# A change to a kernel

A Trainium2 kernel in Tile. Each change is traced through the code before it is run; then its result is given, and at the end why.

## The inputs

From the reference program:

~~~python
D_MODEL = 2048
BATCH = 1
SEQ = 256
DEPTH = 2
CHUNK = 64
Q_BLOCK = 128
N_A_LAYERS = DEPTH // 2
N_B_LAYERS = DEPTH - N_A_LAYERS
HEAD_DIM = 128
DIFF_HEADS = D_MODEL // (2 * HEAD_DIM)
DIFF_VDIM = 2 * HEAD_DIM
FOX_HEADS = D_MODEL // HEAD_DIM
D_FF = 4 * D_MODEL
REL_BUCKETS = 32
REL_MAX_DIST = 128
NORM_EPS = 1e-6
SUBLN_EPS = 1e-5
NEG = -1e30
kernel_name = "yoco_diffattn_fox_hybrid"
_drawn_inputs = setup_inputs
def setup_inputs(seed: int = 0) -> dict:
    key = jax.random.key(seed)
    ks = jax.random.split(key, 24)
    D = D_MODEL
    nrm = jax.random.normal
    f32 = jnp.float32
    return {
        "x": nrm(ks[0], (BATCH, SEQ, D), f32),
        "rel_bias_table": 0.5 * nrm(ks[1], (REL_BUCKETS, DIFF_HEADS), f32),
        "attn_norm_g": 1.0 + 0.02 * nrm(ks[2], (DEPTH, D), f32),
        "mlp_norm_g": 1.0 + 0.02 * nrm(ks[3], (DEPTH, D), f32),
        "w_qkv_a": nrm(ks[4], (N_A_LAYERS, D, 3 * D), f32) * D ** -0.5,
        "lam_q1": 0.1 * nrm(ks[5], (N_A_LAYERS, HEAD_DIM), f32),
        "lam_k1": 0.1 * nrm(ks[6], (N_A_LAYERS, HEAD_DIM), f32),
        "lam_q2": 0.1 * nrm(ks[7], (N_A_LAYERS, HEAD_DIM), f32),
        "lam_k2": 0.1 * nrm(ks[8], (N_A_LAYERS, HEAD_DIM), f32),
        "subln_g": 1.0 + 0.02 * nrm(ks[9], (N_A_LAYERS, DIFF_VDIM), f32),
        "w_o_a": nrm(ks[10], (N_A_LAYERS, D, D), f32) * D ** -0.5,
        "kv_norm_g": 1.0 + 0.02 * nrm(ks[11], (D,), f32),
        "w_k_b": nrm(ks[12], (D, D), f32) * D ** -0.5,
        "w_v_b": nrm(ks[13], (D, D), f32) * D ** -0.5,
        "w_f_b": nrm(ks[14], (D, FOX_HEADS), f32) * D ** -0.5,
        "b_f_b": 2.0 + 0.1 * nrm(ks[15], (FOX_HEADS,), f32),
        "w_q_b": nrm(ks[16], (N_B_LAYERS, D, D), f32) * D ** -0.5,
        "w_o_b": nrm(ks[17], (N_B_LAYERS, D, D), f32) * D ** -0.5,
        "w_mlp_in": nrm(ks[18], (DEPTH, D, D_FF), f32) * D ** -0.5,
        "w_mlp_out": nrm(ks[19], (DEPTH, D_FF, D), f32) * D_FF ** -0.5,
        "final_norm_g": 1.0 + 0.02 * nrm(ks[20], (D,), f32),
    }
def setup_inputs(seed=0):
    import zlib
    import numpy as np
    out = dict(_drawn_inputs(seed))
    spreads = {}
    factors = {'subln_g': 3.795, 'kv_norm_g': 8.0, 'b_f_b': 8.0, 'final_norm_g': 2.858}
    for name, (base, spread) in spreads.items():
        noise = np.random.default_rng([zlib.crc32(name.encode()), seed]).standard_normal(out[name].shape)
        drawn = base * np.exp(spread * noise) if base else spread * noise
        out[name] = __import__('jax').numpy.asarray(drawn.astype(out[name].dtype))
    for name, factor in factors.items():
        out[name] = (out[name] * factor).astype(out[name].dtype)
    return out
~~~

## The kernel

This version passes the check below. Parts that the changes do not touch are left out, as marked.

~~~python
import math
from collections import defaultdict
from contextlib import ExitStack
import numpy as np
import concourse.bass as bass
import concourse.tile as tile
from concourse import mybir
from concourse._compat import with_exitstack
F32 = mybir.dt.float32
F32R = mybir.dt.float32r
I32 = mybir.dt.int32
AF = mybir.ActivationFunctionType
ALU = mybir.AluOpType
AX = mybir.AxisListType
PSUM = bass.MemoryType.PSUM
DRAM = bass.MemoryType.DRAM
P = 128
D = 2048
S = 256
HD = 128
FF = 8192
NA = 8
NF = 16
CW = 512
NCH = D // CW
NEG = -1e30
NORM_EPS = 1e-6
SUBLN_EPS = 1e-5
LAMBDA_INIT = 0.8 - 0.6 * math.exp(-0.3 * 0)
SCALE = HD ** -0.5
NREL = 383
LA = 4
NRAW = 4
NSPL = LA + 1
@with_exitstack
def kernel_body(ctx: ExitStack, tc: tile.TileContext, *args):
# ... lines 37 to 41 left out
    sb = ctx.enter_context(tc.tile_pool(name="sb", bufs=1))
    ps = ctx.enter_context(tc.tile_pool(name="ps", bufs=2, space=PSUM))
    dr = ctx.enter_context(tc.tile_pool(name="dr", bufs=1, space=DRAM))
    ctx.enter_context(tc.manual_schedule())
    for tag in [f"x{i}" for i in range(8)] + [f"hx{i}" for i in range(8)]:
        sb.tile([P, 2, 2 * S], F32R, tag=tag, name=tag)
    for _ in range(4):
        sb.tile([P, 2, 2 * S], F32R, tag="oT", bufs=4, name="oT")
    for tag in ("whi", "wlo"):
        for _ in range(NSPL):
            sb.tile([P, 1024], F32R, tag=tag, bufs=NSPL, name=tag)
    ident = sb.tile([P, P], F32, tag="ident", name="ident")
# ... lines 54 to 56 left out
    tri = sb.tile([P, P], F32, tag="tri", name="tri")
# ... lines 58 to 60 left out
    upto = sb.tile([P, S], F32, tag="upto", name="upto")
# ... lines 62 to 65 left out
    h = [sb.tile([P, 2, CW], F32, tag=f"h{c}", name=f"h{c}") for c in range(NCH)]
    def load_x(c):
        nc.sync.dma_start(out=h[c], in_=x2d[:, c * CW:(c + 1) * CW].rearrange("(m p) f -> p m f", p=P))
    warm = sb.tile([P, 1], F32, tag="warm", name="warm")
    nc.vector.memset(warm, 0.0)
    nc.scalar.activation(out=warm, in_=warm, func=AF.Exp)
    G = sb.tile([P, 82], F32, tag="gains", name="gains")
    nc.scalar.dma_start(out=G, in_=gcols)
    xraw = [sb.tile([P, 8, S], F32, tag="tnc", bufs=2, name="xraw") for _ in range(2)]
    def load_xt(k0, k1):
        nc.sync.dma_start(out=xraw[k0 // 8][:, k0 % 8:(k1 - 1) % 8 + 1, :], in_=xt[:, k0:k1, :])
    lamv = sb.tile([P, 4, HD], F32, tag="zs", bufs=2, name="lamv")
    oh = sb.tile([32, NREL], F32, tag="ssb", bufs=2, name="oh")
    tab = sb.tile([32, NA], F32, tag="tab", name="tab")
    wf_raw = sb.tile([P, 16, NF], F32, tag="osb", bufs=2, name="wf_raw")
    bf = sb.tile([P, NF], F32, tag="bf", name="bf")
    wfs = sb.tile([P, 16, 2 * NF], F32R, tag="wfs", name="wfs")
    def load_small():
        nc.sync.dma_start(out=oh, in_=onehot)
        nc.sync.dma_start(out=tab, in_=rel_table)
        for i, a in enumerate((lq1, lk1, lq2, lk2)):
            nc.sync.dma_start(out=lamv[:, i, :], in_=a[0:1, :].broadcast_to([P, HD]))
        nc.sync.dma_start(out=wf_raw, in_=w_f.rearrange("(k p) f -> p k f", p=P))
        nc.sync.dma_start(out=bf, in_=b_f.rearrange("(o f) -> o f", o=1).broadcast_to([P, NF]))
    def scale_gains():
        nc.vector.tensor_scalar(out=G[:, 80:82], in0=G[:, 80:82], scalar1=1.0 - LAMBDA_INIT,
                                scalar2=None, op0=ALU.mult)
    g_attn = [G[:, 0:16], G[:, 16:32]]
    g_mlp = [G[:, 32:48], G[:, 48:64]]
    g_kv = G[:, 64:80]
    g_sub = G[:, 80:82]
    pre, mid, post = (defaultdict(list) for _ in range(3))
    order = []
    class Gran:
        def __init__(self, src, kk):
            self.src, self.kk = src, kk
    class Unit:
        def __init__(self, kind, gs, xs, done):
            self.kind, self.gs, self.xs, self.done = kind, gs, xs, done
            self.nk = sum(g.kk for g in gs)
            self.acc, self.bank, self.start, self.apart = None, None, None, False
        def all(self):
            order.extend((self, i, (0, 1)) for i in range(len(self.gs)))
            return self
    def unit_b(W, r0, nk, c0, xs, done):
        gs = []
        for k in range(0, nk, 2):
            src = W[r0 + k * P:r0 + (k + 2) * P, c0:c0 + CW].rearrange("(k p) c -> p k c", p=P)
            gs.append(Gran(src, 2))
        return Unit("B", gs, xs, done)
    def unit_a(W, c0, xs, done):
        gs = []
        for k in range(0, 16, 4):
            src = W[k * P:(k + 4) * P, c0:c0 + 256].rearrange("(k p) c -> p k c", p=P)
            gs.append(Gran(src, 4))
        return Unit("A", gs, xs, done)
    def load(g):
        g.raw = sb.tile([P, 1024], F32, tag="raw", bufs=NRAW, name="raw")
        nc.sync.dma_start(out=g.raw.rearrange("p (k c) -> p k c", k=g.kk), in_=g.src)
    def split_tiles(g):
        g.hi = sb.tile([P, 1024], F32R, tag="whi", bufs=NSPL, name="whi")
        g.lo = sb.tile([P, 1024], F32R, tag="wlo", bufs=NSPL, name="wlo")
    def split(g):
        split_tiles(g)
        nc.scalar.copy(out=g.hi, in_=g.raw)
    def split_low(g):
        nc.vector.tensor_tensor(out=g.lo, in0=g.raw, in1=g.hi, op=ALU.subtract)
    def mm_b(u, g, k0, ms):
        bank, nk, xs = u.bank, u.nk, u.xs()
        hi = g.hi.rearrange("p (k c) -> p k c", k=2)
        lo = g.lo.rearrange("p (k c) -> p k c", k=2)
        for j in range(2):
            k = k0 + j
            xt = xs[k // 2][:, k % 2, :]
            for m in ms:
                xh, xl = xt[:, m * P:(m + 1) * P], xt[:, S + m * P:S + (m + 1) * P]
                nc.tensor.matmul(bank[m], xh, hi[:, j, :], start=k == 0, stop=False)
                nc.tensor.matmul(bank[m], xh, lo[:, j, :], start=False, stop=False)
                nc.tensor.matmul(bank[m], xl, hi[:, j, :], start=False, stop=k == nk - 1)
    def mm_a(u, i):
        bank, xs = u.bank, u.xs()
        def tiles(i):
            for j in range(4):
                k = 4 * i + j
                for n in range(2):
                    yield k, n, xs[k // 2][:, k % 2, :], slice(j * 256 + n * P, j * 256 + (n + 1) * P)
        def high(i):
            for k, n, xt, w in tiles(i):
                nc.tensor.matmul(bank[n], u.gs[i].hi[:, w], xt, start=k == 0, stop=k == 15)
        def low(i):
            for k, n, xt, w in tiles(i):
                nc.tensor.matmul(bank[n][:, 0:S], u.gs[i].lo[:, w], xt[:, 0:S], start=False, stop=False)
        first, second = (high, low) if i < 2 else (low, high)
        first(i)
        if i % 2:
            second(i - 1)
            second(i)
    def new_x(tag):
        return sb.tile([P, 2, 2 * S], F32R, tag=tag, name=tag)
    def turn(c, tps):
        for b in range(2):
            for j in range(2):
                for m in range(2):
                    f = (2 * b + j) * P
                    nc.tensor.transpose(tps[b][:, (j * 2 + m) * P:(j * 2 + m + 1) * P],
                                        h[c][:, m, f:f + P], ident)
    def split_turned(c, tps, gain, dst, bs=(0, 1)):
        at = [(b, j, 4 * c + 2 * b + j) for b in bs for j in range(2)]
        for b, j, k in at:
            nc.scalar.activation(out=dst[2 * c + b][:, j, 0:S], in_=tps[b][:, j * S:(j + 1) * S],
                                 func=AF.Copy, scale=gain[:, k:k + 1])
        for b, j, k in at:
            nc.vector.scalar_tensor_tensor(out=dst[2 * c + b][:, j, S:2 * S], in0=tps[b][:, j * S:(j + 1) * S],
                                           scalar=gain[:, k:k + 1], in1=dst[2 * c + b][:, j, 0:S],
                                           op0=ALU.mult, op1=ALU.subtract)
    def banks():
        return [ps.tile([P, 512], F32, tag="tp", name="tp") for _ in range(2)]
    def squares(c, stat):
        for m in range(2):
            junk = sb.tile([P, CW], F32, tag="junk", name="junk")
            nc.scalar.activation(out=junk, in_=h[c][:, m, :], func=AF.Square,
                                 accum_out=stat[:, m, c:c + 1])
    def rsqrt(ssum, n, scale, eps, name, bufs=1):
        v = sb.tile([P, n], F32, tag="rs_v", bufs=2, name="rs_v")
        w = sb.tile([P, n], F32, tag="rs_w", bufs=2, name="rs_w")
        t = sb.tile([P, n], F32, tag="rs_t", bufs=2, name="rs_t")
        y = sb.tile([P, n], F32, tag=name, bufs=bufs, name=name)
        nc.vector.tensor_scalar(out=v, in0=ssum, scalar1=scale, scalar2=eps, op0=ALU.mult, op1=ALU.add)
        nc.vector.tensor_scalar(out=y.bitcast(I32), in0=v.bitcast(I32), scalar1=-0.5,
                                scalar2=1597463007.0, op0=ALU.mult, op1=ALU.add)
        nc.vector.tensor_scalar(out=w, in0=v, scalar1=-0.5, scalar2=None, op0=ALU.mult)
        for _ in range(3):
            for i in range(n):
                c = slice(i, i + 1)
                nc.vector.scalar_tensor_tensor(out=t[:, c], in0=y[:, c], scalar=w[:, c], in1=y[:, c],
                                               op0=ALU.mult, op1=ALU.mult)
            for i in range(n):
                c = slice(i, i + 1)
                nc.vector.scalar_tensor_tensor(out=y[:, c], in0=t[:, c], scalar=1.5, in1=y[:, c],
                                               op0=ALU.add, op1=ALU.mult)
        return y
    class Norm:
        def __init__(self):
            self.stat = sb.tile([P, 2, NCH], F32, tag="stat", bufs=2, name="stat")
        def reduce(self):
            ss = sb.tile([P, 2], F32, tag="ss", bufs=2, name="ss")
            nc.vector.tensor_reduce(out=ss, in_=self.stat, op=ALU.add, axis=AX.X)
            self.root(ss)
        def root(self, ss):
            self.rstd = rsqrt(ss, 2, 1.0 / D, NORM_EPS, "rstd", bufs=2)
        def diag(self):
            self.dg = sb.tile([P, 2, P], F32, tag="dg", name="dg")
            for m in range(2):
                nc.vector.tensor_scalar(out=self.dg[:, m, :], in0=ident, scalar1=self.rstd[:, m:m + 1],
                                        scalar2=None, op0=ALU.mult)
        def spread(self):
            self.rp = ps.tile([P, 512], F32, tag="sc", name="rp")
            for m in range(2):
                nc.tensor.matmul(self.rp[:, m * P:(m + 1) * P], ones, self.dg[:, m, :], start=True, stop=True)
        def keep(self, with_scale=False):
            self.R = sb.tile([P, S], F32, tag="R", bufs=2, name="R")
            nc.vector.tensor_copy(out=self.R, in_=self.rp[:, 0:S])
            if with_scale:
                self.Rq = sb.tile([P, S], F32, tag="Rq", name="Rq")
                nc.scalar.mul(out=self.Rq, in_=self.rp[:, 0:S], mul=SCALE)
        def plan(self, s, with_scale=False, lag=1):
            mid[s].append(self.reduce)
            mid[s].append(self.diag)
            post[s + lag].append(self.spread)
            pre[s + lag + 1].append(lambda: self.keep(with_scale))
    def pair_sum(u):
        z1 = sb.tile([P, 2, S], F32, tag="z1", bufs=2, name="z1")
        zs = sb.tile([P, 2, S], F32, tag="zs", bufs=2, name="zs")
        nc.scalar.copy(out=z1, in_=u.acc[:, :, S:2 * S])
        nc.vector.tensor_tensor(out=zs, in0=u.acc[:, :, 0:S], in1=z1, op=ALU.add)
        return zs
    def scaled_qk(u, R, tag):
        zs = pair_sum(u)
        t = sb.tile([P, 2, S], F32, tag=tag, bufs=2, name=tag)
        nc.vector.tensor_tensor(out=t, in0=zs, in1=R.unsqueeze(1).broadcast_to([P, 2, S]), op=ALU.mult)
        return t
    def add_to_h(u, c):
        for m in range(2):
            nc.vector.tensor_tensor(out=h[c][:, m, :], in0=u.bank[m], in1=h[c][:, m, :], op=ALU.add)
    XT = {}
    n0 = Norm()
    XT["x"] = [new_x(f"x{i}") for i in range(8)]
    bias = {}
    def bias_rows():
        bias["p"] = ps.tile([P, 512], F32, tag="sc", name="bp")
        nc.tensor.matmul(bias["p"][0:NA, 0:NREL], tab, oh, start=True, stop=True)
    def bias_out():
        bs = sb.tile([NA, 512], F32, tag="e", bufs=2, name="bs")
        nc.vector.tensor_copy(out=bs[:, 0:NREL], in_=bias["p"][0:NA, 0:NREL])
        F = dr.tile([NA, NREL], F32, tag="F", name="F")
        nc.scalar.dma_start(out=F, in_=bs[:, 0:NREL])
        bias["F"] = F
    def bias_in():
        T = sb.tile([P, NA, S], F32, tag="tnc", bufs=2, name="T")
        F = bias["F"]
        src = bass.AP(F.tensor, F.offset, [[1, P], [NREL, NA], [1, S]])
        nc.scalar.dma_start(out=T, in_=src)
        nc.gpsimd.memset(T[0:64, :, 0:64], NEG)
        bias["T"] = T
    def build_lambda():
        pr = sb.tile([P, 2, HD], F32, tag="z1", bufs=2, name="lpr")
        nc.vector.tensor_tensor(out=pr, in0=lamv[:, 0:4:2, :], in1=lamv[:, 1:4:2, :], op=ALU.mult)
        sm = sb.tile([P, 2], F32, tag="lsm", name="lsm")
        nc.vector.tensor_reduce(out=sm, in_=pr, op=ALU.add, axis=AX.X)
        ex = sb.tile([P, 2], F32, tag="lex", name="lex")
        nc.scalar.activation(out=ex, in_=sm, func=AF.Exp)
        nl = sb.tile([P, 1], F32, tag="nlam", name="nlam")
        nc.vector.tensor_tensor(out=nl, in0=ex[:, 1:2], in1=ex[:, 0:1], op=ALU.subtract)
        nc.vector.tensor_scalar(out=nl, in0=nl, scalar1=-LAMBDA_INIT, scalar2=None, op0=ALU.add)
        bias["nlam"] = nl
    vt = {}
    qk = {}
    oT = {}
    hT = {}
    def v_done(key, norm, lag=1):
        def done(u, e, ms):
            def evac():
                t = sb.tile([P, 2, CW], F32, tag="v", bufs=2, name="v")
                for m in range(2):
                    nc.scalar.activation(out=t[:, m, :], in_=u.bank[m], func=AF.Copy,
                                         scale=norm.rstd[:, m:m + 1])
                vt[key] = t
            pre[e + lag].insert(0, evac)
        return done
    def qk_done(key, R, tag, then=None):
        def done(u, e, ms):
            def evac():
                qk[key] = scaled_qk(u, R(), tag)
            pre[e + 1].insert(0, evac)
            if then is not None:
                then(e)
        return done
    def diff_head(hd):
        p, hl = hd // 2, hd % 2
        st = {}
        def scores():
            q, k = qk["q", hd], qk["k", hd]
            for qt in range(2):
                nk = P * (qt + 1)
                t = ps.tile([P, 2, S], F32, tag="sc", name="sc")
                for c in range(2):
                    nc.tensor.matmul(t[:, c, 0:nk], q[:, c, qt * P:(qt + 1) * P], k[:, c, 0:nk],
                                     start=True, stop=True)
                st["sc", qt] = t
        def softmax(qt):
            def run():
                nk = P * (qt + 1)
                sc = st["sc", qt]
                s = sb.tile([P, 2, S], F32, tag="ssb", bufs=2, name="ssb")
# ... lines 320 to 322 left out
                nm = sb.tile([P, 2], F32, tag="nm", bufs=2, name="nm")
                nc.vector.tensor_reduce(out=nm, in_=s[:, :, 0:nk], op=ALU.max, axis=AX.X, negate=True)
                e = sb.tile([P, 2, S], F32, tag="e", bufs=2, name="e")
                rs = sb.tile([P, 2], F32, tag="rsum", bufs=2, name="rsum")
                for c in range(2):
                    nc.scalar.activation(out=e[:, c, 0:nk], in_=s[:, c, 0:nk], func=AF.Exp,
                                         bias=nm[:, c:c + 1], accum_out=rs[:, c:c + 1])
                st["e", qt] = e, rs
            return run
        def weights(qt):
            def run():
                nk = P * (qt + 1)
                e, rs = st["e", qt]
                rr = sb.tile([P, 2], F32, tag="rr", bufs=2, name="rr")
                nc.vector.reciprocal(out=rr, in_=rs)
                nc.vector.tensor_tensor(out=rr[:, 1:2], in0=rr[:, 1:2], in1=bias["nlam"], op=ALU.mult)
                nc.vector.tensor_scalar(out=e[:, 1, 0:nk], in0=e[:, 1, 0:nk], scalar1=rr[:, 1:2],
                                        scalar2=None, op0=ALU.mult)
                nc.vector.scalar_tensor_tensor(out=e[:, 0, 0:nk], in0=e[:, 0, 0:nk], scalar=rr[:, 0:1],
                                               in1=e[:, 1, 0:nk], op0=ALU.mult, op1=ALU.add)
                st["a", qt] = e
            return run
        def turn_a():
            t = ps.tile([P, 512], F32, tag="tp", name="tpa")
            nc.tensor.transpose(t[:, 0:P], st["a", 0][:, 0, 0:P], ident)
            nc.tensor.transpose(t[:, P:2 * P], st["a", 1][:, 0, 0:P], ident)
            nc.tensor.transpose(t[:, 2 * P:3 * P], st["a", 1][:, 0, P:2 * P], ident)
            st["tpa"] = t
        def keep_a():
            t = sb.tile([P, 3 * P], F32, tag="aT", bufs=4, name="aT")
            nc.scalar.copy(out=t, in_=st["tpa"][:, 0:3 * P])
            st["aT"] = t
        def av():
            o = ps.tile([P, 2, S], F32, tag="sc", name="o")
            a, v = st["aT"], vt["a", p]
            cs = slice(hl * S, (hl + 1) * S)
            nc.tensor.matmul(o[:, 0, :], a[:, 0:P], v[:, 0, cs], start=True, stop=True)
            nc.tensor.matmul(o[:, 1, :], a[:, P:2 * P], v[:, 0, cs], start=True, stop=False)
            nc.tensor.matmul(o[:, 1, :], a[:, 2 * P:3 * P], v[:, 1, cs], start=False, stop=True)
            st["o"] = o
        def take_o():
            o = sb.tile([P, 2, S], F32, tag="osb", bufs=2, name="osb")
            nc.scalar.copy(out=o, in_=st["o"])
            ss = sb.tile([P, 2], F32, tag="oss", bufs=2, name="oss")
            for qt in range(2):
                junk = sb.tile([P, CW], F32, tag="junk", name="junk")
                nc.scalar.activation(out=junk[:, 0:S], in_=o[:, qt, :], func=AF.Square,
                                     accum_out=ss[:, qt:qt + 1])
            st["osb"], st["ss"] = o, ss
        def norm_o():
            r = rsqrt(st["ss"], 2, 1.0 / S, SUBLN_EPS, "orstd", bufs=2)
            o = st["osb"]
            for qt in range(2):
                nc.vector.tensor_scalar(out=o[:, qt, :], in0=o[:, qt, :], scalar1=r[:, qt:qt + 1],
                                        scalar2=None, op0=ALU.mult)
        def turn_o():
            t = ps.tile([P, 512], F32, tag="tp", name="tpo")
            for v in range(2):
                for qt in range(2):
                    nc.tensor.transpose(t[:, (v * 2 + qt) * P:(v * 2 + qt + 1) * P],
                                        st["osb"][:, qt, v * P:(v + 1) * P], ident)
            st["tpo"] = t
        def split_o():
            d = new_x(f"hx{hd}")
            for v in range(2):
                src = st["tpo"][:, v * S:(v + 1) * S]
                nc.scalar.activation(out=d[:, v, 0:S], in_=src, func=AF.Copy, scale=g_sub[:, v:v + 1])
                nc.vector.scalar_tensor_tensor(out=d[:, v, S:2 * S], in0=src, scalar=g_sub[:, v:v + 1],
                                               in1=d[:, v, 0:S], op0=ALU.mult, op1=ALU.subtract)
            oT["a", hd] = d
        def plan(e):
            post[e + 2].append(scores)
            mid[e + 3].append(softmax(0))
            mid[e + 4].append(softmax(1))
            mid[e + 4].append(weights(0))
            mid[e + 5].append(weights(1))
            post[e + 6].append(turn_a)
            pre[e + 7].append(keep_a)
            post[e + 7].append(av)
            pre[e + 8].append(take_o)
            mid[e + 9].append(norm_o)
            post[e + 10].append(turn_o)
            pre[e + 11].append(split_o)
        return plan
    def h_done(c, norm, gain, key, with_scale=False):
        def done(u, e, ms):
            tb = {}
            def first():
                add_to_h(u, c)
                if c == 0:
                    norm.__init__()
                    XT[key] = [None] * 8
                squares(c, norm.stat)
            def turned():
                tb["t"] = banks()
                turn(c, tb["t"])
            def parts():
                for b in range(2):
                    XT[key][2 * c + b] = new_x(f"x{2 * c + b}")
                split_turned(c, tb["t"], gain, XT[key])
                if key == "kv":
                    hT[c] = sb.tile([P, 2, 2 * S], F32, tag="oT", bufs=4, name="hT")
                    for b in range(2):
                        nc.scalar.copy(out=hT[c][:, b, :], in_=tb["t"][b])
            mid[e + 1].append(first)
            post[e + 2 + (c == 1)].append(turned)
            pre[e + 3 + (c == 1)].append(parts)
            if c == NCH - 1:
                norm.plan(e + 3, with_scale)
        return done
    def h_add(c):
        def done(u, e, ms):
            mid[e + 1].append(lambda: add_to_h(u, c))
        return done
    n_mlp0, n_att1, n_mlp1 = (Norm.__new__(Norm) for _ in range(3))
    def qkv_a(p):
        xs = lambda: XT["x"]
        unit_b(w_qkv[0], 0, 16, 2 * D + p * CW, xs,
               v_done(("a", p), n0, 1 if p else 4)).all()
        for hl in range(2):
            hd = 2 * p + hl
            unit_a(w_qkv[0], hd * S, xs, qk_done(("q", hd), lambda: n0.R, "q")).all()
            unit_a(w_qkv[0], D + hd * S, xs, qk_done(("k", hd), lambda: n0.R, "k", diff_head(hd))).all()
    def wo(W, kind, p0, p1, dones):
        us = [unit_b(W[0], p0 * S, 2 * (p1 - p0), c * CW,
                     lambda: [oT[kind, p] for p in range(p0, p1) if (kind, p) in oT], dones[c]) for c in range(NCH)]
        n = p1 - p0
        order.extend((u, i, (0, 1)) for u in us[:2] for i in range(n - 1))
        order.extend((u, n - 1, (0, 1)) for u in us[:2])
        for u in us[2:]:
            u.all()
    adds = [h_add(c) for c in range(NCH)]
    for p in range(4):
        qkv_a(p)
    wo(w_o_a, "a", 0, NA, [h_done(c, n_mlp0, g_mlp[0], "m0") for c in range(NCH)])
    HX = {}
    def mlp(l, norm, key, last, start=None):
        for q in range(4):
            hk = (l, q)
            HX[hk] = [None] * 8
            for j in range(8):
                def done(u, e, ms, j=j, hk=hk):
                    def evac():
                        zs = pair_sum(u)
                        r = sb.tile([P, 2, S], F32, tag="ssb", bufs=2, name="r")
                        nc.vector.scalar_tensor_tensor(
                            out=r, in0=zs, scalar=0.0, in1=norm.R.unsqueeze(1).broadcast_to([P, 2, S]),
                            op0=ALU.max, op1=ALU.mult)
                        s = sb.tile([P, 2, S], F32, tag="e", bufs=2, name="s")
                        nc.vector.tensor_tensor(out=s, in0=r, in1=r, op=ALU.mult)
                        t = new_x(f"hx{j}")
                        nc.scalar.copy(out=t[:, :, 0:S], in_=s)
                        nc.vector.tensor_tensor(out=t[:, :, S:2 * S], in0=s, in1=t[:, :, 0:S], op=ALU.subtract)
                        HX[hk][j] = t
                    pre[e + 1].append(evac)
                u = unit_a(w_in[l], (q * 8 + j) * 256, lambda: XT[key], done).all()
                if q == 0 and j == 0:
                    u.start = start
            for c in range(NCH):
                u = unit_b(w_out[l], q * D, 16, c * CW, lambda hk=hk: HX[hk], adds[c] if q < 3 else last[c])
                if l == 1 and q == 3 and c == NCH - 1:
                    u.apart = True
                    order.extend((u, i, (0, 1)) for i in range(4))
                    order.extend((u, i, (m,)) for m in range(2) for i in range(4, 8))
                else:
                    u.all()
    mlp(0, n_mlp0, "m0", [h_done(c, n_att1, g_kv, "kv", True) for c in range(NCH)])
    fg = {}
    def gates(s0):
        def small(tag, bufs=1):
            return sb.tile([P, 2, NF], F32, tag=tag, bufs=bufs, name=tag)
        def product():
            fp = ps.tile([P, 512], F32, tag="sc", name="fp")
            for k in range(16):
                nc.tensor.matmul(fp[0:2 * NF, :], wfs[:, k, :], XT["kv"][k // 2][:, k % 2, :],
                                 start=k == 0, stop=k == 15)
            fg["fp"] = fp
        def taken():
            z1 = sb.tile([2 * NF, S], F32, tag="z1", bufs=2, name="fg_z1")
            z = sb.tile([2 * NF, S], F32, tag="zs", bufs=2, name="fg_z")
            nc.scalar.copy(out=z1, in_=fg["fp"][0:2 * NF, S:2 * S])
            nc.vector.tensor_tensor(out=z, in0=fg["fp"][0:2 * NF, 0:S], in1=z1, op=ALU.add)
            fg["z"] = z
        def turned():
            t = ps.tile([P, 512], F32, tag="sc", name="zt")
            for m in range(2):
                nc.tensor.transpose(t[:, m * 2 * NF:(m + 1) * 2 * NF], fg["z"][:, m * P:(m + 1) * P],
                                    ident[0:2 * NF, 0:2 * NF])
            fg["zt"] = t
        def gate1():
            zc = sb.tile([P, 2, 2 * NF], F32, tag="fg_zc", name="fg_zc")
# ... lines 514 to 519 left out
            n = small("fg_n")
            nc.vector.tensor_scalar(out=n, in0=z, scalar1=0.0, scalar2=None, op0=ALU.min)
            a = small("fg_a")
            nc.vector.scalar_tensor_tensor(out=a, in0=n, scalar=2.0, in1=z, op0=ALU.mult, op1=ALU.subtract)
            t = small("fg_t")
            nc.scalar.activation(out=t, in_=a, func=AF.Exp)
            fg["n"], fg["t"] = n, t
        def gate2():
            t = fg["t"]
            d = small("fg_a")
            nc.vector.tensor_scalar(out=d, in0=t, scalar1=2.0, scalar2=None, op0=ALU.add)
            nc.vector.reciprocal(out=d, in_=d)
            s = small("fg_s")
            nc.vector.tensor_tensor(out=s, in0=t, in1=d, op=ALU.mult)
            s2 = small("fg_s2")
            nc.vector.tensor_tensor(out=s2, in0=s, in1=s, op=ALU.mult)
            p = small("fg_p")
            nc.vector.tensor_scalar(out=p, in0=s2, scalar1=1.0 / 17, scalar2=1.0 / 15, op0=ALU.mult, op1=ALU.add)
            fg["s"], fg["s2"], fg["p"] = s, s2, p
        def gate3(cs):
            def run():
                p, s2 = fg["p"], fg["s2"]
                for c in cs:
                    nc.vector.tensor_tensor(out=p, in0=p, in1=s2, op=ALU.mult)
                    nc.vector.tensor_scalar(out=p, in0=p, scalar1=1.0 / c, scalar2=None, op0=ALU.add)
            return run
        def gate4():
            p = fg["p"]
            nc.vector.tensor_tensor(out=p, in0=p, in1=fg["s"], op=ALU.mult)
            lf = small("fg_lf")
            nc.vector.scalar_tensor_tensor(out=lf, in0=p, scalar=-2.0, in1=fg["n"], op0=ALU.mult, op1=ALU.add)
            fg["lf"] = lf
        def sums():
            t = ps.tile([P, 512], F32, tag="sc", name="cs")
            lf = fg["lf"]
            nc.tensor.matmul(t[0:NF, 0:S], lf[:, 0, :], upto, start=True, stop=False)
            nc.tensor.matmul(t[0:NF, P:S], lf[:, 1, :], upto[:, 0:P], start=False, stop=True)
            fg["cs"] = t
        def kept():
            c = sb.tile([NF, S], F32, tag="z1", bufs=2, name="fg_c")
            n = sb.tile([NF, S], F32, tag="zs", bufs=2, name="fg_nc")
            nc.scalar.copy(out=c, in_=fg["cs"][0:NF, 0:S])
            nc.vector.tensor_scalar(out=n, in0=fg["cs"][0:NF, 0:S], scalar1=-1.0, scalar2=None, op0=ALU.mult)
            C = dr.tile([NF, S], F32, tag="C", name="C")
            nc.sync.dma_start(out=C, in_=n)
            fg["c"], fg["C"] = c, C
        def by_token():
            t = ps.tile([P, 512], F32, tag="sc", name="ctp")
            for m in range(2):
                nc.tensor.transpose(t[:, m * NF:(m + 1) * NF], fg["c"][:, m * P:(m + 1) * P],
                                    ident[0:NF, 0:NF])
            fg["ctp"] = t
        def kept_ct():
            ct = sb.tile([P, 2, NF], F32, tag="ct", name="ct")
            nc.vector.tensor_copy(out=ct.rearrange("p m f -> p (m f)"), in_=fg["ctp"][:, 0:2 * NF])
            fg["ct"] = ct
            spread_c(0)
# ... lines 577 to 588 left out
    def spread_c(g):
        t = sb.tile([P, 4, 3 * P], F32, tag="tnc", bufs=2, name="NC")
        C = fg["C"][4 * g:4 * g + 4, :]
        nc.sync.dma_start(out=t[:, :, 0:P], in_=C[:, 0:P].unsqueeze(0).broadcast_to([P, 4, P]))
        nc.sync.dma_start(out=t[:, :, P:3 * P], in_=C.unsqueeze(0).broadcast_to([P, 4, S]))
        for i in (0, 2):
            nc.gpsimd.tensor_tensor(out=t[:, :, i * P:(i + 1) * P], in0=t[:, :, i * P:(i + 1) * P],
                                    in1=tri.unsqueeze(1).broadcast_to([P, 4, P]), op=ALU.add)
        fg["NC", g] = t
    def fox_pair(g, i):
        st = {}
        def scores():
            q, k = qk["fq", g, i], qk["fk", g, i]
            for qt in range(2):
                nk = P * (qt + 1)
                t = ps.tile([P, 2, S], F32, tag="sc", name="sc")
                for c in range(2):
                    nc.tensor.matmul(t[:, c, 0:nk], q[:, c, qt * P:(qt + 1) * P], k[:, c, 0:nk],
                                     start=True, stop=True)
                st["sc", qt] = t
        def softmax(qt):
            def run():
                nk = P * (qt + 1)
                sc = st["sc", qt]
                NC = fg["NC", g]
                s = sb.tile([P, 2, S], F32, tag="ssb", bufs=2, name="ssb")
                j0 = 0 if qt == 0 else P
                for c in range(2):
                    hd = 4 * g + 2 * i + c
# ... lines 618 to 620 left out
                nm = sb.tile([P, 2], F32, tag="nm", bufs=2, name="nm")
                nc.vector.tensor_reduce(out=nm, in_=s[:, :, 0:nk], op=ALU.max, axis=AX.X, negate=True)
                e = sb.tile([P, 2, S], F32, tag="e", bufs=2, name="e")
                rs = sb.tile([P, 2], F32, tag="rsum", bufs=2, name="rsum")
                for c in range(2):
                    nc.scalar.activation(out=e[:, c, 0:nk], in_=s[:, c, 0:nk], func=AF.Exp,
                                         bias=nm[:, c:c + 1], accum_out=rs[:, c:c + 1])
                st["e", qt] = e, rs
            return run
        def weights(qt):
            def run():
                nk = P * (qt + 1)
                e, rs = st["e", qt]
                rr = sb.tile([P, 2], F32, tag="rr", bufs=2, name="rr")
                nc.vector.reciprocal(out=rr, in_=rs)
                for c in range(2):
                    nc.vector.tensor_scalar(out=e[:, c, 0:nk], in0=e[:, c, 0:nk], scalar1=rr[:, c:c + 1],
                                            scalar2=None, op0=ALU.mult)
                st["a", qt] = e
            return run
        def turn_a():
            for c in range(2):
                t = ps.tile([P, 512], F32, tag="tp", name="tpa")
                nc.tensor.transpose(t[:, 0:P], st["a", 0][:, c, 0:P], ident)
                nc.tensor.transpose(t[:, P:2 * P], st["a", 1][:, c, 0:P], ident)
                nc.tensor.transpose(t[:, 2 * P:3 * P], st["a", 1][:, c, P:2 * P], ident)
                st["tpa", c] = t
        def keep_a():
            for c in range(2):
                t = sb.tile([P, 3 * P], F32, tag="aT", bufs=4, name="aT")
                nc.scalar.copy(out=t, in_=st["tpa", c][:, 0:3 * P])
                st["aT", c] = t
        def av():
            o = ps.tile([P, 2, S], F32, tag="sc", name="o")
            v = vt["f", g]
            for c in range(2):
                a = st["aT", c]
                cs = slice((2 * i + c) * P, (2 * i + c + 1) * P)
                nc.tensor.matmul(o[:, c, :], v[:, 0, cs], a[:, 0:S], start=True, stop=False)
                nc.tensor.matmul(o[:, c, P:S], v[:, 1, cs], a[:, S:S + P], start=False, stop=True)
            st["o"] = o
        def split_o():
            d = sb.tile([P, 2, 2 * S], F32R, tag="oT", bufs=4, name="oT")
            nc.scalar.copy(out=d[:, :, 0:S], in_=st["o"])
            nc.vector.tensor_tensor(out=d[:, :, S:2 * S], in0=st["o"], in1=d[:, :, 0:S], op=ALU.subtract)
            oT["f", 2 * g + i] = d
        def plan(e, e_av):
            post[e + 2].append(scores)
            mid[e + 3].append(softmax(0))
            mid[e + 4].append(softmax(1))
            mid[e + 4].append(weights(0))
            mid[e + 5].append(weights(1))
            post[e + 6].append(turn_a)
            pre[e + 7].append(keep_a)
            post[e_av].append(av)
            pre[e_av + 1].append(split_o)
        return plan
    def v_first(s0):
        gates(s0 + 4)
        xq_plan(s0)
    def xq_plan(s0):
        XT["q"] = [None] * 8
        for c in range(NCH):
            def parts(c=c):
                for b in range(2):
                    XT["q"][2 * c + b] = new_x(f"hx{2 * c + b}")
                split_turned(c, [hT[c][:, 0, :], hT[c][:, 1, :]], g_attn[1], XT["q"])
            pre[s0 + 4 + 2 * c].append(parts)
    def qkv_f(g):
        xk = lambda: XT["kv"]
        u = unit_b(w_v, 0, 16, g * CW, xk, v_done(("f", g), n_att1))
        if g == 0:
            u.start = v_first
        if g < 3:
            u.all()
        for i in range(2):
            unit_a(w_k, (2 * g + i) * S, xk, qk_done(("fk", g, i), lambda: n_att1.R, "k")).all()
            plan = fox_pair(g, i)
            def then(e, plan=plan, i=i):
                plan(e, e + 7 if g < 3 else e + 17 - 7 * i)
                if i == 1 and g < 3:
                    pre[e + 6].append(lambda: spread_c(g + 1))
            unit_a(w_q[0], (2 * g + i) * S, lambda: XT["q"],
                   qk_done(("fq", g, i), lambda: n_att1.Rq, "q", then)).all()
        if g == 3:
            u.all()
# ... lines 707 to 711 left out
    qkv_f(3)
    wo(w_o_b, "f", 4, 8, [h_done(c, n_mlp1, g_mlp[1], "m1") for c in range(NCH)])
    fin = {}
    def fin_start(s0):
        fin["s"] = sb.tile([P, 2, NCH + 1], F32, tag="fins", name="fins")
        gf = sb.tile([P, D], F32, tag="tnc", bufs=2, name="gf")
        nc.sync.dma_start(out=gf, in_=fin_g.rearrange("(o f) -> o f", o=1).broadcast_to([P, D]))
        fin["g"] = gf
    def fin_done(c):
        def done(u, e, ms):
            def first():
                for m in ms:
                    cuts = (0, CW) if c < NCH - 1 else (0, CW // 2, CW)
                    for i, (lo, hi) in enumerate(zip(cuts, cuts[1:])):
                        t = h[c][:, m, lo:hi]
                        nc.vector.tensor_tensor(out=t, in0=u.bank[m][:, lo:hi], in1=t, op=ALU.add)
                        junk = sb.tile([P, CW], F32, tag="junk", name="junk")
                        nc.scalar.activation(out=junk[:, lo:hi], in_=t, func=AF.Square,
                                             accum_out=fin["s"][:, m, c + i:c + i + 1])
                    if c < NCH - 1:
                        t = h[c][:, m, :]
                        nc.vector.tensor_tensor(out=t, in0=t, in1=fin["g"][:, c * CW:(c + 1) * CW], op=ALU.mult)
            def last():
                m = ms[0]
                ss = sb.tile([P, 1], F32, tag="ss", bufs=2, name="ss")
                nc.vector.tensor_reduce(out=ss, in_=fin["s"][:, m, :], op=ALU.add, axis=AX.X)
                r = rsqrt(ss, 1, 1.0 / D, NORM_EPS, "rstd", bufs=2)
                for cc in range(NCH):
                    t = h[cc][:, m, :]
                    if cc == 3:
                        nc.vector.scalar_tensor_tensor(out=t, in0=t, scalar=r, in1=fin["g"][:, cc * CW:(cc + 1) * CW],
                                                       op0=ALU.mult, op1=ALU.mult)
                    elif cc == 1:
                        nc.scalar.activation(out=t, in_=t, func=AF.Copy, scale=r)
                    else:
                        nc.vector.tensor_scalar(out=t, in0=t, scalar1=r, scalar2=None, op0=ALU.mult)
                    nc.sync.dma_start(out=out2d[m * P:(m + 1) * P, cc * CW:(cc + 1) * CW], in_=t)
            pre[e + 1].append(first)
            if c == NCH - 1:
                pre[e + 1].append(last)
        return done
    mlp(1, n_mlp1, "m1", [fin_done(c) for c in range(NCH)], fin_start)
    grs, at = [], []
    for u, i, ms in order:
        if u.gs[i] not in grs[-2 * NSPL:]:
            grs.append(u.gs[i])
        at.append(len(grs))
    n, ng = len(order), len(grs)
    def parts0(i):
        d = XT["x"][i]
        at = [(j, xraw[i // 4][:, 2 * i % 8 + j, :], g_attn[0][:, 2 * i + j:2 * i + j + 1]) for j in range(2)]
        for j, src, gain in at:
            nc.scalar.activation(out=d[:, j, 0:S], in_=src, func=AF.Copy, scale=gain)
        for j, src, gain in at:
            nc.vector.scalar_tensor_tensor(out=d[:, j, S:2 * S], in0=src, scalar=gain, in1=d[:, j, 0:S],
                                           op0=ALU.mult, op1=ALU.subtract)
    def half(k):
        return slice(k * CW, (k + 1) * CW)
    g = grs[0]
    g.raw = sb.tile([P, 1024], F32, tag="raw", bufs=NRAW, name="raw")
# ... lines 772 to 777 left out
    busy = sb.tile([P, CW], F32, tag="junk", name="busy")
    nc.vector.memset(busy, 0.0)
    up = ps.tile([P, 2, 512], F32, tag="acc", name="up")
# ... lines 781 to 785 left out
        nc.scalar.copy(out=g.hi[:, half(k)], in_=g.raw[:, half(k)])
# ... lines 787 to 798 left out
    def split_wf():
        nc.scalar.copy(out=wfs[:, :, 0:NF], in_=wf_raw)
        nc.vector.tensor_tensor(out=wfs[:, :, NF:2 * NF], in0=wf_raw, in1=wfs[:, :, 0:NF], op=ALU.subtract)
# ... lines 802 to 805 left out
    def squares0(c):
        nc.scalar.activation(out=sq[c], in_=xraw[c // 2][:, c % 2 * 4:c % 2 * 4 + 4, :].rearrange("p k t -> p (k t)"),
                             func=AF.Square)
    def sum0(a, b):
        nc.vector.tensor_tensor(out=sq[a], in0=sq[a], in1=sq[b], op=ALU.add)
    def fold0():
        fold = sb.tile([P, S], F32, tag="dg", name="fold")
        nc.vector.tensor_reduce(out=fold, in_=sq[0].rearrange("p (k t) -> p t k", k=4), op=ALU.add, axis=AX.X)
        tb["fold"] = fold
    def token_sums():
        t = ps.tile([P, 512], F32, tag="sc", name="ss0")
        for m in range(2):
            nc.tensor.matmul(t[:, m:m + 1], tb["fold"][:, m * P:(m + 1) * P], ones[:, 0:1], start=True, stop=True)
        tb["ss"] = t
    tb = {}
    for c, at0 in enumerate((3, 4, 5, 6)):
        pre[at0].append(lambda c=c: squares0(c))
# ... lines 823 to 838 left out
    for s in range(n + 2):
# ... lines 840 to 851 left out
        if s < n:
            u, i, ms = order[s]
            if u.bank is None:
                if u.apart:
                    u.bank = [ps.tile([P, 512], F32, tag="sc", name="sc") for _ in range(2)]
                else:
                    u.acc = ps.tile([P, 2, 512], F32, tag="acc", name="acc")
# ... lines 859 to 871 left out
def bucket_onehot():
    rel = np.arange(127, 127 - NREL, -1)
    n = np.abs(rel)
    large = 8 + sum((n >= t).astype(np.int64) for t in (12, 16, 23, 32, 46, 64, 91))
    b = np.where(rel > 0, 16, 0) + np.where(n < 8, n, large)
    return (np.arange(32)[:, None] == b[None, :]).astype(np.float32)
def feature_major(x):
    return np.ascontiguousarray(x[0].T.reshape(16, P, S).transpose(1, 0, 2))
def gain_columns(*gs):
    return np.ascontiguousarray(np.concatenate([g.reshape(-1, P) for g in gs]).T)
_INS = ["x", "rel_bias_table", "w_qkv_a", "lam_q1", "lam_k1", "lam_q2", "lam_k2", "w_o_a",
        "w_k_b", "w_v_b", "w_f_b", "b_f_b", "w_q_b", "w_o_b", "w_mlp_in", "w_mlp_out", "final_norm_g"]
def build(shapes):
    import concourse.bacc as bacc
    nc = bacc.Bacc("TRN2", target_bir_lowering=False, num_devices=1, dynamic_dma_scratch_size=1024)
    args = [nc.dram_tensor(f"in_{k}", shapes[k], F32, kind="ExternalInput").ap() for k in _INS]
    args.append(nc.dram_tensor("in_onehot", (32, NREL), F32, kind="ExternalInput").ap())
    args.append(nc.dram_tensor("in_xt", (P, 16, S), F32, kind="ExternalInput").ap())
    args.append(nc.dram_tensor("in_gains", (P, 82), F32, kind="ExternalInput").ap())
    args.append(nc.dram_tensor("out_0", (1, S, D), F32, kind="ExternalOutput").ap())
    with tile.TileContext(nc) as tc:
        kernel_body(tc, *args)
    return nc
def kernel(**inputs):
    from concourse.bass_utils import run_bass_kernel_spmd
    arrays = {f"in_{k}": np.ascontiguousarray(inputs[k]) for k in _INS}
    nc = build({k: arrays[f"in_{k}"].shape for k in _INS})
    arrays["in_onehot"] = bucket_onehot()
    arrays["in_xt"] = feature_major(arrays["in_x"])
    arrays["in_gains"] = gain_columns(*(np.asarray(inputs[k]) for k in ("attn_norm_g", "mlp_norm_g", "kv_norm_g",
                                                                        "subln_g")))
    r = run_bass_kernel_spmd(nc, [arrays], core_ids=[0])
    return r.results[0]["out_0"]
~~~

## The check

Each version is built for the chip and then run in the instruction-level simulator with its race detector on. The run must end, and the outputs must be finite and agree with the reference within bounds. A version can fail by a data race, a semaphore race, a deadlock, NaN or inf, wrong values, a read of memory that it has not written, or a refusal by the build. The simulator fills memory that was never written with NaN and refuses most reads of bytes that still belong to an earlier tile. Tile gives a tile its slot at its first write; tiles of one tag take their slots in the order in which the code first writes them, while other ready work may be reordered; a deadlock over slots is found when the kernel is built.

## Change 1, to the kernel above

~~~diff
--- before.py
+++ after.py
@@ -169,15 +169,31 @@
                     f = (2 * b + j) * P
                     nc.tensor.transpose(tps[b][:, (j * 2 + m) * P:(j * 2 + m + 1) * P],
                                         h[c][:, m, f:f + P], ident)
-    def split_turned(c, tps, gain, dst, bs=(0, 1)):
-        at = [(b, j, 4 * c + 2 * b + j) for b in bs for j in range(2)]
-        for b, j, k in at:
-            nc.scalar.activation(out=dst[2 * c + b][:, j, 0:S], in_=tps[b][:, j * S:(j + 1) * S],
-                                 func=AF.Copy, scale=gain[:, k:k + 1])
-        for b, j, k in at:
-            nc.vector.scalar_tensor_tensor(out=dst[2 * c + b][:, j, S:2 * S], in0=tps[b][:, j * S:(j + 1) * S],
-                                           scalar=gain[:, k:k + 1], in1=dst[2 * c + b][:, j, 0:S],
+    def split_turned(c, src, gain, dst):
+        at = [(*src[f], dst[2 * c + f // 2], f % 2, gain[:, 4 * c + f:4 * c + f + 1]) for f in range(4)]
+        for t, view, d, j, w in at:
+            nc.scalar.activation(out=view(d[:, j, 0:S]), in_=t, func=AF.Copy, scale=w)
+        for t, view, d, j, w in at:
+            nc.vector.scalar_tensor_tensor(out=view(d[:, j, S:2 * S]), in0=t, scalar=w, in1=view(d[:, j, 0:S]),
                                            op0=ALU.mult, op1=ALU.subtract)
+    def to_blocks(b, src):
+        nc.vector.transpose(out=b.rearrange("p b k j -> p k b j"), in_=src)
+    def blocks_out(tag, *bs):
+        X = dr.tile([P, 4, sum(b.shape[2] for b in bs) * 32], F32, tag=tag, bufs=2, name=tag)
+        at = 0
+        for b in bs:
+            n = b.shape[2] * 32
+            nc.sync.dma_start(out=X[:, :, at:at + n], in_=b.rearrange("p b k j -> p b (k j)"))
+            at += n
+        return X
+    def blocks_in(r, X):
+        for b in range(4):
+            nc.sync.dma_start(out=r[32 * b:32 * b + 32].rearrange("p a k j -> p a (k j)"),
+                              in_=X[:, b, :].rearrange("(a i) x -> i a x", i=32))
+    def four(t, k):
+        return t.rearrange("p (b k j) -> p b k j", b=4, k=k)
+    def by_turn(t):
+        return t.rearrange("p (m a j) -> p m a j", a=4, j=32)
     def banks():
         return [ps.tile([P, 512], F32, tag="tp", name="tp") for _ in range(2)]
     def squares(c, stat):
@@ -300,6 +316,13 @@
             if then is not None:
                 then(e)
         return done
+    def tiled(t):
+        return t.rearrange("p (k b j) -> p k b j", b=4, j=32)
+    rooms = {}
+    def scratch(key=0):
+        if key not in rooms:
+            rooms[key] = sb.tile([P, 2048], F32, tag="tnc", bufs=2, name="room")
+        return rooms[key]
     def diff_head(hd):
         p, hl = hd // 2, hd % 2
         st = {}
@@ -407,29 +430,50 @@
     def h_done(c, norm, gain, key, with_scale=False):
         def done(u, e, ms):
             tb = {}
+            beside = key == "kv" or c < NCH - 1
+            lag = 3 if c == 1 and key != "kv" else 0
             def first():
                 add_to_h(u, c)
                 if c == 0:
                     norm.__init__()
                     XT[key] = [None] * 8
                 squares(c, norm.stat)
+            def blocks():
+                b = scratch(key)[:, 0:1024].rearrange("p (b f m j) -> p b f m j", b=4, f=4, m=2)
+                for m in range(2):
+                    to_blocks(b[:, :, :, m, :], tiled(h[c][:, m, :]))
+            def send():
+                tb["X"] = blocks_out("hX", four(scratch(key)[:, 0:1024], 8))
+            def back():
+                if key == "kv":
+                    t = hT[c] = sb.tile([P, 1024], F32, tag="oT", bufs=4, name="hT")
+                else:
+                    t = scratch(key)[:, 1024:2048]
+                blocks_in(four(t, 8), tb["X"])
+                tb["t"] = turned_tiles(t)
             def turned():
-                tb["t"] = banks()
-                turn(c, tb["t"])
+                t = banks()
+                turn(c, t)
+                tb["t"] = [(t[f // 2][:, f % 2 * S:(f % 2 + 1) * S], lambda x: x) for f in range(4)]
             def parts():
                 for b in range(2):
                     XT[key][2 * c + b] = new_x(f"x{2 * c + b}")
                 split_turned(c, tb["t"], gain, XT[key])
-                if key == "kv":
-                    hT[c] = sb.tile([P, 2, 2 * S], F32, tag="oT", bufs=4, name="hT")
-                    for b in range(2):
-                        nc.scalar.copy(out=hT[c][:, b, :], in_=tb["t"][b])
             mid[e + 1].append(first)
-            post[e + 2 + (c == 1)].append(turned)
-            pre[e + 3 + (c == 1)].append(parts)
+            if beside:
+                mid[e + 1 + lag].append(blocks)
+                pre[e + 2 + lag].append(send)
+                pre[e + 3 + lag].append(back)
+                pre[e + 6 + lag].append(parts)
+            else:
+                post[e + 2].append(turned)
+                pre[e + 3].append(parts)
             if c == NCH - 1:
                 norm.plan(e + 3, with_scale)
         return done
+    def turned_tiles(t):
+        t = t.rearrange("p (a f m j) -> p a f m j", a=4, f=4, m=2)
+        return [(t[:, :, f, :, :].rearrange("p a m j -> p m a j"), by_turn) for f in range(4)]
     def h_add(c):
         def done(u, e, ms):
             mid[e + 1].append(lambda: add_to_h(u, c))
@@ -684,7 +728,7 @@
             def parts(c=c):
                 for b in range(2):
                     XT["q"][2 * c + b] = new_x(f"hx{2 * c + b}")
-                split_turned(c, [hT[c][:, 0, :], hT[c][:, 1, :]], g_attn[1], XT["q"])
+                split_turned(c, turned_tiles(hT[c]), g_attn[1], XT["q"])
             pre[s0 + 4 + 2 * c].append(parts)
     def qkv_f(g):
         xk = lambda: XT["kv"]
~~~

### Trace

1. The hunks, in order.
- `split_turned` now takes four `(tile, view)` pairs.
- `to_blocks`, `blocks_out`, `blocks_in`, `four` and `by_turn` are new. They touch DRAM tag "hX" (`bufs=2`) and the sync queue.
- `tiled` and `scratch` are new. `scratch(key)` makes one [P, 2048] F32 tile per key, tag "tnc", `bufs=2`.
- `h_done` sends most chunks through vector transpose, DRAM and back. PSUM "tp" is kept only for chunk 3 of "m0" and "m1".
- `hT[c]` becomes [P, 1024] F32, tag "oT", filled by DMA.
- `turned_tiles` is new, and `xq_plan` passes `turned_tiles(hT[c])`.

2. Is the layout right? `tiled(h[c][:, m, :])` is p, k=4, b=4, j=32. Each 32x32 block is transposed within its partition group, so room[32q+i, b, f, m, j] = h[token 128m+32q+j, feature 128f+32b+i]. `blocks_out` stores X as [128, 4, 256], since 8*32 = 256. `blocks_in` reads `X[:, b, :].rearrange("(a i) x -> i a x", i=32)` into partitions 32b..32b+31. The result is r[32b+i, a, f, m, j] = h[128m+32a+j, 128f+32b+i]. `turned_tiles` orders it p, m, a, j, and `by_turn` orders the output identically. Feature 32b+i lands on its own partition, so the indices agree.

3. Are the new operands legal? The VectorE page of the Trainium skill gives the vector transpose as independent 32x32 blocks in SBUF, which is what `to_blocks` uses: SBUF in and out, all starting at partition 0. The output has three free dims (4, 4, 32) with steps 64, 256, 1. The view in `split_turned` has three as well (m, a, j). Both SBUF inputs of `scalar_tensor_tensor` start at partition 0. DMA partitions come from the leading dim: `r[32 * b:32 * b + 32]` keeps partition first, and the partition regrouping is on the DRAM side. The Trainium skill does not say whether the builder takes every such pattern for a transpose; nothing printed refuses it.

4. Is there room in "tnc"? The room is 2048*4 = 8192 bytes, and `xraw` and `T` are 8*256*4 = 8192 bytes. The slots do not grow. First writes run xraw, xraw, T, room m0, room kv, NC 0 to 3, room m1, gf. Room m0 follows the second xraw, long dead. Room kv follows T, whose last softmax precedes `wo`. NC 0 follows room m0, and NC 1 follows room kv, which is last read by chunk 3's `send`. Room m1 follows NC 2, and gf follows NC 3. Each predecessor's accesses come earlier in the code order, so no slot cycle appears. "oT" keeps 4096 bytes per slot.

5. Who fills "hX"? `send` traces `blocks_out` before `back` traces `blocks_in`, at steps e+2+lag and e+3+lag. The DMA page says two DMAs on one queue are not ordered by the queue alone; here X is a Tile DRAM tile, so the read after write gets its semaphore from Tile. That closes.

6. The rooms are shared between chunks. For keys other than "kv", the returned data goes to `t = scratch(key)[:, 1024:2048]`, the same half for c = 0, 1, 2, and stays needed until `parts` at e+6+lag. Can a later `back` overwrite it before an earlier `parts`?

First "m0": `wo(w_o_a, "a", 0, NA, ...)` has nk = 16, 8 granules and n = 8. Units 0 and 1 place their last granules next to each other, at steps s and s+1. Units 2 and 3 then run alone, ending at s+9 and s+17.
- c=0: blocks mid[s+1], send pre[s+2], back pre[s+3], parts pre[s+6].
- c=1, lag 3: blocks mid[s+5], send pre[s+6], back pre[s+7], parts pre[s+10].
- c=2, lag 0: blocks mid[s+10], send pre[s+11], back pre[s+12], parts pre[s+15].

Back of c=1 (s+7) follows parts of c=0 (s+6), and back of c=2 (s+12) follows parts of c=1 (s+10). "m0" is sound.

7. "kv": the units come from `mlp`, each `unit_b` of 16 k-tiles with 8 granules through `u.all()`, so ends are 8 steps apart. `back` writes a separate `hT[c]` per chunk, and only the lower half of the room is reused, after its `send`. Chunk 3's parts move from e+3 to e+6. The next unit, v of `qkv_f(0)`, starts at e+1 and reads `xs[6]` at e+7, which is after. The step at which `gates` runs `product` is in left-out lines, so nothing is concluded from it. `xq_plan` reads `hT[3]` at e+11, after `back` at e+3.

8. "m1": `wo(w_o_b, "f", 4, 8, [h_done(c, n_mlp1, g_mlp[1], "m1") ...])` has `2 * (p1 - p0)` = 8 k-tiles, 4 granules and n = 4. The order is u0 0..2, u1 0..2, u0 3 at step s, u1 3 at s+1, then u2 0..3 ending at s+5 and u3 ending at s+9.
- c=0: back pre[s+3], parts pre[s+6].
- c=1, e = s+1, lag 3: blocks mid[s+5], send pre[s+6], back pre[s+7], parts pre[s+10].
- c=2, e = s+5, lag 0: blocks mid[s+6], send pre[s+7], back pre[s+8], parts pre[s+11].

Back of c=2 at s+8 writes `rooms["m1"][:, 1024:2048]` two steps before parts of c=1 at s+10 reads it. Any constant offset between e and the loop's s cancels in that difference.

9. Could something separate the two? `rooms[key]` is created once (`if key not in rooms`), and `tb["t"]` holds only views of that tile. The order in which the code is traced is therefore back c=1, back c=2, parts c=1, parts c=2. Tile tracks write-after-write and read-after-write in that order, so all accesses are synchronised: no race is left, and parts of c=1 waits for the c=2 data. It is one live tile, written throughout, so neither the NaN fill nor the earlier-tile refusal is met.

`XT["m1"][2]` and `[3]` therefore receive features 1024..1535 of h, multiplied by chunk 1's gain columns, in place of features 512..1023. `[4]` and `[5]` get the same chunk with its proper gains.

10. Are the other readers in "m1" in time? u0 of `mlp(1)` starts at s+10: i=1 at s+11 needs chunk 1 (s+10), i=2 at s+12 needs chunk 2 (s+11), and i=3 at s+13 needs chunk 3, from PSUM at pre[s+12]. All exist when traced.

The lower half also holds: blocks of c=2 at mid[s+6] follow send of c=1 at pre[s+6] if a step runs pre before mid, and that loop is left out. The fault in step 8 does not depend on it, since both sides are in pre at different steps.

11. Size of the effect: a quarter of the input features of the second layer's MLP are replaced by finite, independent values. All its hidden units `relu(x W)^2` change at order one, and `add_to_h` and the final norm carry that to the output.

12. Weighing: the overwrite in the m1 room is certain on every schedule, because it lies in program order. The left-out step of `product` and builder limits on the transpose pattern are only possibilities. The forecast is a run that ends with finite but wrong outputs, caused by chunk 2's `blocks_in` landing in the shared half-room before chunk 1's `parts` has read it.

Verdict before the run: it gives wrong values (chance of passing: 6 in 100).

### Result

The version was refused by the build.

~~~text
AssertionError: scalar_tensor_tensor: in0 lowers to [[2048, 128], [32, 2], [256, 4], [1, 32]], which has 3 free dimensions of more than one element; the compiler back end takes at most two besides the partition dimension (contiguous dimensions merge: slice or rearrange the operand so that they do, or issue one scalar_tensor_tensor per outer index) (the compiler back end: "ScalarTensorTensor instruction requires 2D or 3D inputs")
  line 937, in build: kernel_body(tc, *args)
  line 885, in kernel_body: f()
  line 461, in parts: split_turned(c, tb["t"], gain, XT[key])
  line 177, in split_turned: nc.vector.scalar_tensor_tensor(out=view(d[:, j, S:2 * S]), in0=t, scalar=w, in1=view(d[:, j, 0:S]),
~~~

## Trying a fix

The build refuses in0 of scalar_tensor_tensor: besides the partition pair [2048, 128] it has [32, 2], [256, 4], [1, 32]. `turned_tiles` builds these as m, a, j from the room's a, f, m, j order; steps 32 and 256 cannot merge. Change 1's low-half call in `split_turned` passes them whole. It must run once per m, which leaves a and j; `xq_plan` shares that call. The PSUM pair needs the same outer index, so `by_turn` belongs there too. Behind this stands the overwrite of steps 8 and 9: in "m1", chunk 2's `back` at s+8 precedes chunk 1's `parts` at s+10. Running `parts` at e+4+lag puts it at s+8, appended by the earlier `done`, without another room.

~~~diff
--- before.py
+++ after.py
@@ -175,6 +175,8 @@
             nc.scalar.activation(out=view(d[:, j, 0:S]), in_=t, func=AF.Copy, scale=w)
         for t, view, d, j, w in at:
-            nc.vector.scalar_tensor_tensor(out=view(d[:, j, S:2 * S]), in0=t, scalar=w, in1=view(d[:, j, 0:S]),
-                                           op0=ALU.mult, op1=ALU.subtract)
+            hi, lo = view(d[:, j, 0:S]), view(d[:, j, S:2 * S])
+            for m in range(2):
+                nc.vector.scalar_tensor_tensor(out=lo[:, m, :, :], in0=t[:, m, :, :], scalar=w, in1=hi[:, m, :, :],
+                                               op0=ALU.mult, op1=ALU.subtract)
     def to_blocks(b, src):
         nc.vector.transpose(out=b.rearrange("p b k j -> p k b j"), in_=src)
@@ -455,5 +457,5 @@
                 t = banks()
                 turn(c, t)
-                tb["t"] = [(t[f // 2][:, f % 2 * S:(f % 2 + 1) * S], lambda x: x) for f in range(4)]
+                tb["t"] = [(by_turn(t[f // 2][:, f % 2 * S:(f % 2 + 1) * S]), by_turn) for f in range(4)]
             def parts():
                 for b in range(2):
@@ -465,5 +467,5 @@
                 pre[e + 2 + lag].append(send)
                 pre[e + 3 + lag].append(back)
-                pre[e + 6 + lag].append(parts)
+                pre[e + 4 + lag].append(parts)
             else:
                 post[e + 2].append(turned)
~~~

Each low-half call now has two free dimensions, a and j, and the contiguous PSUM operands merge. In "m1" the returns and reads become s+3/s+4, s+7/s+8 and s+8/s+9; the shared s+8 list holds chunk 1's `parts` first. No tile is added. The earlier `parts` also helps "kv" chunk 3, whose reader `product` has a left-out step. The main risks are that step and an unseen limit on DMA or transpose patterns; passing is likelier than not. Chance of passing: 74 in 100.

The patched version passed the check.

The run confirms that the patched version is built and gives right values in the simulator; it was not run on a chip. The patch cures the refusal. "It must run once per m" is too strong: one call per a would also do, since m and j then merge into one run in `in0` and leave two dimensions in the output and `in1`. The list order at s+8 guesses when left-out lines call `done`. The e+4 change, not proven alone, moves `parts` for every chunk that returns by DMA; only "m1" has the overwrite, and for that alone chunk 2's return could instead go to the lower half of the room, which no later chunk uses after chunk 2's `send`.

## Why change 1 failed

The message gives the rule: `scalar_tensor_tensor` takes at most two free dimensions of more than one element after contiguous ones merge. Before the change `in0` was `tps[b][:, j * S:(j + 1) * S]`, one contiguous free dimension, which protected this call. The output and `in1` still merge, since `by_turn` keeps 256 contiguous elements in order. The activations over the same views are built earlier in `split_turned` and were accepted, so the limit met here is this instruction's.

On a chip. The build refuses this version, so no program exists and nothing reaches a chip.

The trace in hindsight. Step 3 went wrong. It counted the dimensions, "The view in `split_turned` has three as well (m, a, j)", and then closed on "nothing printed refuses it", a doubt it aimed only at the transpose. It did not ask whether `scalar_tensor_tensor` has a limit of its own. It also did not merge dimensions, which sets the output, one run, apart from `in0`. Other printed calls need at most two, such as `zs` with `norm.R.unsqueeze(1).broadcast_to([P, 2, S])`.

Steps 8 and 9 recount correctly, so the overwrite stands in the failing version's code, but the build stops earlier. No run showed it alone, since the patched version mends both places. Step 12 ranked it first, though a refusal by the build comes before any value.

Step 4 has a false clause, that the last softmax on `T` precedes `wo`. With e the end of the last k unit, `wo` starts at e+1 and the last head's `softmax(1)` is in `mid[e + 4]`. Room kv is first written much later, so the slot order stands.

To carry over. When a change hands a permuted view to `scalar_tensor_tensor`, write out each operand's steps and counts, merge what is contiguous, and check that at most two free dimensions remain. Acceptance of the same view by an activation does not settle it.
